# A change to a kernel

A Trainium2 kernel in raw Bass. Each change is traced through the code before it is run; then its result is given, and at the end why.

## The inputs

From the reference program:

~~~python
D_MODEL = 1024
BATCH = 1
SEQ = 256
DEPTH = 2
N_MIXERS = 2
N_META = 16
GDN_HEADS = 8
GDN_HEAD_DIM = 128
GDN_WIDTH = GDN_HEADS * GDN_HEAD_DIM
GDN_CONV = 4
CHUNK = 64
META_PAD = (-N_META) % CHUNK
SC_WIDTH = D_MODEL
SC_CONV = 3
D_FF = 2816
FFN_CONV = 3
N_LAYERS_A = (DEPTH + 1) // 2
N_LAYERS_B = DEPTH // 2
ALPHA = (2.0 * DEPTH) ** 0.25
BETA_INIT = (8.0 * DEPTH) ** -0.25
LN_EPS = 1e-5
RMS_EPS = 1e-6
L2_EPS = 1e-6
DEPTH_2 = 1
FOURIER_GROUPS = 4
FOURIER_WIDTH = D_MODEL // 2
FOURIER_GROUP_DIM = FOURIER_WIDTH // FOURIER_GROUPS
MLA_HEADS = 8
QK_NOPE_DIM = 64
QK_ROPE_DIM = 32
V_HEAD_DIM = (D_MODEL // 2) // MLA_HEADS
Q_LORA_RANK = 384
KV_LORA_RANK = 256
Q_BLOCK = 128
ROPE_THETA = 10000.0
NORM_EPS = 1e-6
N_ADA = 9
W_IN_COLS = FOURIER_WIDTH + Q_LORA_RANK + KV_LORA_RANK + QK_ROPE_DIM + 2 * D_MODEL
SPLIT_1 = FOURIER_WIDTH
SPLIT_2 = SPLIT_1 + Q_LORA_RANK
SPLIT_3 = SPLIT_2 + KV_LORA_RANK
SPLIT_4 = SPLIT_3 + QK_ROPE_DIM
_drawn_inputs = setup_inputs
def setup_inputs(seed=0):
    out = dict(first_inputs(seed))
    for name, value in second_inputs(seed + 1).items():
        if name != "x":
            out[name + "_2"] = value
    return out
def setup_inputs(seed=0):
    import zlib
    import numpy as np
    out = dict(_drawn_inputs(seed))
    spreads = {}
    factors = {'a_norm': 8.0,
     'ada_b_2': 4.644,
     'ffn1_norm_2': 8.0,
     'mix_norm_2': 8.0,
     'q_norm_2': 8.0,
     'w_q_up_2': 8.0,
     'kv_norm_2': 8.0,
     'w_kv_up_2': 4.573,
     'w_mla_out_2': 4.599,
     'ffn2_norm_2': 64.0,
     'final_norm_2': 8.847}
    for name, (base, spread) in spreads.items():
        noise = np.random.default_rng([zlib.crc32(name.encode()), seed]).standard_normal(out[name].shape)
        drawn = base * np.exp(spread * noise) if base else spread * noise
        out[name] = __import__('jax').numpy.asarray(drawn.astype(out[name].dtype))
    for name, factor in factors.items():
        out[name] = (out[name] * factor).astype(out[name].dtype)
    return out
~~~

## The kernel

This version passes the check below. Parts that the changes do not touch are left out, as marked.

~~~python
from contextlib import ExitStack
import numpy as np
import concourse.bass as bass
from concourse import mybir
F32 = mybir.dt.float32
F32R = mybir.dt.float32r
I32 = mybir.dt.int32
ALU = mybir.AluOpType
ACT = mybir.ActivationFunctionType
AX = mybir.AxisListType
P = 128
D = 1024
KT = D // P
SEQ = 256
META = 16
TOK = SEQ + META
D_FF = 2816
FT = D_FF // P
HEADS = 8
NBLK = 2 * HEADS + 1
MB = NBLK - 1
GROUPS = [(0, 4), (4, 4), (8, 4), (12, 4), (16, 1)]
ALPHA = (2.0 * 2) ** 0.25
LN_EPS, RMS_EPS, L2_EPS, NORM_EPS = 1e-5, 1e-6, 1e-6, 1e-6
SM_SCALE = 96 ** -0.5
PI_IN = float(np.nextafter(np.float32(np.pi), np.float32(0)))
TWO_PI = (6.28125, 0.0019350051879882812, 3.019916050e-7)
LEVELS = 7
META_LEVELS = 4
MERGES = [(l, g) for l in range(1, LEVELS) for g in range(len(GROUPS)) if l < META_LEVELS or g < 4]
MERGE_AT = {m: j for j, m in enumerate(MERGES)}
TURNS = [m for m in MERGES if (m[0] + 1, m[1]) in MERGE_AT]
TURN_AT = {m: j for j, m in enumerate(TURNS)}
# ... lines 34 to 37 left out
SLOTS = 4
SLOT_BLOCKS = FT // 2
U_V, U_Z = 2 * KT, 3 * KT
U_FIRST, U_NEXT = (U_V, U_V + 1, U_V + 2), U_V + 3
# ... lines 42 to 66 left out
HID_AT = {"up0": 0, "b_gate": FT, "up1": FT + KT, "up2": 2 * FT + KT, "up3": 3 * FT + KT}
SUMS_AT = {i: i * KT for i in range(8)}
X_LAT, X_UF, X_GA, X_Q, X_K, X_V, X_GB, X_GC, X_FO, X_MO, X_OUT = 1, 6, 10, 14, 17, 19, 20, 28, 32, 36, 40
RHS_AT = {"x": 0, "gdn": 8, "ln0": 16, "ln1": 24, "ln2": 32, "rms0": 40, "rms1": 48, "rms2": 56}
C_IDENT, C_MEAN, C_ONES, C_CAUSAL, C_CAUSAL_META, C_SAME_META, C_LEVEL = range(7)
# ... lines 72 to 93 left out
def build(nc, io):
    ctx = ExitStack()
    with ctx:
        sem = lambda name: ctx.enter_context(nc.semaphore(name))
        base = (nc.sbuf_base + 63) // 32 * 32
        spot = [base]
        def at(name, shape, dt, offset):
            return nc.alloc_sbuf_tensor_at(name, shape, dt, offset=offset)
        def new(name, shape, dt=F32):
            size = int(np.prod(shape[1:])) * 4
            spot[0] += (size + 31) // 32 * 32
            return at(name, shape, dt, spot[0] - (size + 31) // 32 * 32)
# ... lines 106 to 108 left out
        hf = new("hf", [P, KT, TOK])
        xb_at = spot[0]
        xb = new("xb", [P, KT, TOK])
        hhi = new("hhi", [P, KT, TOK], F32R)
        hlo_at = spot[0]
        hlo = new("hlo", [P, KT, TOK], F32R)
        sqb = at("sqb", [P, KT, TOK], F32, hlo_at)
        arena = spot[0]
# ... lines 117 to 119 left out
        ada_end = spot[0] + 8 * D * 4
        spot[0] = ada_end
        ring_at = spot[0]
        ring = new("ring", [P, 2, D])
        tb = new("tb", [P, 2, TOK])
        ab = new("ab", [P, 2, TOK])
        sb = new("sb", [P, 2, TOK])
        cm = new("cm", [P, N_CONST, P])
        vec = new("vec", [P, N_VEC])
        small = new("small", [P, 512])
        small_end = spot[0]
        spot[0] += 2 * SEQ * 4
        assert spot[0] <= nc.sbuf_usable_end, spot[0]
        spot[0] = arena
        kvq = new("kvq", [P, 24 * 2 * P])
        kvqm = new("kvqm", [P, 24 * META])
# ... lines 136 to 146 stand in the diff
        vn = at("vn", [P, HEADS, P], F32, ring_at + HEADS * P * 4)
        wab = at("wab", [P, KT, 2 * HEADS], F32, ring_at)
        never = at("never", [P, 2, P], F32, ring_at + 4096)
        abt = at("abt", [P, TOK], F32, ring_at + 1024)
        abm = at("abm", [P, P], F32, ring_at + 1024 + TOK * 4)
        spot[0] = arena
        krot = new("krot", [P, SEQ])
        lat = new("lat", [P, 5, SEQ])
        uf = new("uf", [P, 4, SEQ])
        dft = new("dft", [P, 5, SEQ])
# ... lines 157 to 163 left out
        rot = at("rot", [P, HEADS, SEQ], F32, ring_at)
        lsq = at("lsq", [P, 5, SEQ], F32, spot[0])
        fhi = new("fhi", [P, 4, SEQ], F32R)
        flo = new("flo", [P, 4, SEQ], F32R)
        assert spot[0] <= ring_at - SEQ * 4, (spot[0], ring_at)
        rt = at("rt", [P, SEQ], F32, ring_at - SEQ * 4)
        spot[0] = arena + SEQ * 4
        ohi = new("ohi", [P, 4, SEQ], F32R)
        olo = new("olo", [P, 4, SEQ], F32R)
        pr = at("pr", [P, 2, 2, SEQ], F32, ring_at)
        pt = at("pt", [P, 2, 2, SEQ], F32, ring_at + 4 * SEQ * 4)
        outb = at("outb", [P, KT, SEQ], F32, arena)
        cs = at("cs", [P, 2, SEQ], F32, small_end)
        pos = at("pos", [P, SEQ], I32, small_end)
        ps = [ctx.enter_context(nc.psum_tensor(f"ps{i}", [P, 512], F32)) for i in range(8)]
# ... lines 179 to 187 left out
        a_tap, a_conv, a_act = sem("a_tap"), sem("a_conv"), sem("a_act")
# ... lines 189 to 194 left out
        ident = cm[:, C_IDENT, :]
        ones = cm[:, C_ONES, :]
# ... lines 197 to 199 left out
        sq_gdn, mm_norm, cols_ready, d_diff, d_exp, m_ready = (sem(n) for n in ("sq_gdn", "mm_norm", "cols_ready", "d_diff", "d_exp", "m_ready"))
        mm_gb, mm_cb, mm_tr, tr_read, mm_x, x_ready, mm_y, tu_ready, gu0_ready, mm_t0, qg_ready = (sem(n) for n in ("mm_gb", "mm_cb", "mm_tr", "tr_read", "mm_x", "x_ready", "mm_y", "tu_ready", "gu0_ready", "mm_t0", "qg_ready"))
        gu_ready, mm_turn = sem("gu_ready"), sem("mm_turn")
        mm_v0, v0_read, vm_ready, mm_s0, mm_o0, s_ready = (sem(n) for n in ("mm_v0", "v0_read", "vm_ready", "mm_s0", "mm_o0", "s_ready"))
        mm_ks, r_ready, mm_vn, vn_ready, mm_ds, mm_o, o_read, og_ready = (sem(n) for n in ("mm_ks", "r_ready", "mm_vn", "vn_ready", "mm_ds", "mm_o", "o_read", "og_ready"))
# ... lines 205 to 228 left out
        def blocks_at(kind, b0, n):
            at_ = kind * MB * P + b0 * P
            return kvq[:, at_:at_ + n * P] if b0 < MB else kvqm[:, kind * P:(kind + 1) * P]
        def S_(i):
            return small[:, i * NBLK:(i + 1) * NBLK]
        def split_hi(act, t, s, blocks):
# ... lines 235 to 239 left out
            nc.scalar.activation(whi[:, s, 0:blocks * P], raw[:, s, 0:blocks * P], ACT.Copy).then_inc(hi_split, 1)
# ... lines 241 to 292 left out
        def _(pool):
            for g, (b0, n) in enumerate(GROUPS):
                pool.wait_ge(mm_cb, g + 1)
                pool.wait_ge(d_exp, 2 * g + 2)
                q_ = blocks_at(1, b0, n)
                nc.gpsimd.tensor_tensor(q_, q_, gt[:, b0:b0 + n, :].rearrange("p b t -> p (b t)"), ALU.mult).then_inc(qg_ready, 1)
# ... lines 299 to 309 left out
        def _(act):
            mine = Steps(act, act_step)
            def rhs_round(version, k, src, n):
                nc.scalar.activation(hhi[:, k, 0:n], src, ACT.Copy).then_inc(rhs_hi, 1)
            act.wait_ge(ang_ready, 1)
            nc.scalar.activation(cs[64:96, 1, :], tb[64:96, 1, 0:SEQ], ACT.Sin)
            nc.scalar.activation(cs[64:96, 0, :], ab[64:96, 1, 0:SEQ], ACT.Sin).then_inc(cs_ready, 1)
            for k in range(KT):
                act.wait_ge(ld_x, 16 * KT)
                rhs_round("x", k, hf[:, k, :], TOK)
            for s in range(SLOTS):
                split_hi(act, 0, s, KT)
            def a_silu(u, p):
# ... lines 323 to 328 stand in the diff
                    act.wait_ge(unit_done, u + 1)
                    if s > 1 or before:
                        act.wait_ge(a_act, u - 1)
                    nc.scalar.activation(tb[:, s % 2, :], ps[s][:, 0:TOK], ACT.Copy,
# ... lines 333 to 338 stand in the diff
            nc.scalar.activation(S_(4), S_(3), ACT.Exp, scale=-1.0).then_inc(g_act, 1)
            nc.scalar.activation(S_(5), S_(1), ACT.Exp, scale=-1.0).then_inc(g_act, 1)
            nc.scalar.activation(S_(6), vec[:, V_ALOG:V_ALOG + NBLK], ACT.Exp).then_inc(g_act, 1)
            act.wait_ge(g_act, 1)
            nc.scalar.activation(S_(4), S_(4), ACT.Ln, bias=1.0).then_inc(g_act, 1)
            a_kvq(1)
            act.wait_ge(g_dve, 2)
            nc.scalar.activation(S_(9), S_(7), ACT.Exp).then_inc(g_act, 1)
            nc.scalar.activation(S_(10), S_(10), ACT.Exp).then_inc(g_act, 1)
            nc.scalar.activation(S_(11), S_(8), ACT.Exp).then_inc(g_act, 1)
            with act.Fori(2, U_V // SLOTS) as i:
# ... lines 350 to 358 stand in the diff
                nc.scalar.activation(tb[:, s % 2, :], ps[s][:, 0:TOK], ACT.Copy, scale=col(u * 4 + (V_ACONV + 3))).then_inc(a_tap, 1)
                split_hi(act, u // SLOTS + 1, s, KT)
            for u in (*U_FIRST, U_NEXT):
                a_v(u)
                a_silu(u, u % 2)
            for g, (b0, n) in enumerate(GROUPS):
                act.wait_ge(d_diff, g + 1)
                nc.scalar.activation(ex[:, b0:b0 + n, :], ex[:, b0:b0 + n, :], ACT.Exp).then_inc(d_exp, 1)
                nc.scalar.activation(gt[:, b0:b0 + n, :], ps[4][:, 0:n * P].rearrange("p (b t) -> p b t", t=P), ACT.Exp).then_inc(d_exp, 1)
                if g < 4:
# ... lines 369 to 389 stand in the diff
                nc.scalar.activation(zs[:, u - U_Z, :], ps[s][:, TOK - N_A:TOK], ACT.Silu).then_inc(tiles_read, 1)
                split_hi(act, u // SLOTS + 1, s, KT)
            act.wait_ge(mm_v0, 1)
            nc.scalar.activation(vn[:, 7, :], ps[4][:, 0:P], ACT.Copy).then_inc(v0_read, 1)
            a_z(U_Z)
            for q in range(2):
                act.wait_ge(mm_s0, q + 1)
                nc.scalar.activation(st[:, 4 * q:4 * q + 4, :], ps[5 + q][:, :], ACT.Copy).then_inc(s_ready, 1)
            a_z(U_Z + 1)
            act.wait_ge(mm_o0, 1)
            nc.scalar.activation(ot[:, MB, :], ps[7][:, 0:P], ACT.Copy).then_inc(o_read, 1)
            for c in range(2):
                a_z(U_Z + 2 * c + 2)
                for q in range(2):
# ... lines 404 to 415 stand in the diff
                act.wait_ge(og_ready, h + 1)
                nc.scalar.activation(hhi[:, h, 0:N_A], ogb[:, h, :], ACT.Copy).then_inc(rhs_hi, 1)
            def act_splits(phase):
                def body(t, i, blocks):
                    for s in range(SLOTS):
                        split_hi(act, t + 1, s, blocks)
                steps(act, phase, body)
            def act_hidden(name, n, taps=None):
                def body(t, i, blocks):
                    for p in range(2):
# ... lines 426 to 428 left out
                        if taps is not None:
                            c = j + CONV_AT[name]
                            nc.scalar.activation(tb[:, p, 0:n], ps[s0][:, 0:n], ACT.Copy, scale=col(j * 3 + taps)).then_inc(f_tap, 1)
# ... lines 432 to 439 left out
                        nc.scalar.activation(ahi[:, j, 0:n], ab[:, p, 0:n], ACT.Copy).then_inc(hid_hi, 1)
                steps(act, PH[name], body)
            def act_square(m, n, src):
                nc.scalar.activation(sqb[:, m, 0:n], src[:, m, 0:n], ACT.Square).then_inc(sq_ready, 1)
            def act_norm(i, n, eps, shift, version=None, src=None, ready=None):
                mine(nc.scalar.activation(small[:, 314:315], eps_of(eps), ACT.Abs_reciprocal_sqrt))
                if src is not None:
                    for m in range(KT):
                        ready(m)
                        act_square(m, n, src)
                act.wait_ge(var_mm, i + 1)
                nc.scalar.activation(ab[:, 0, 0:n], ps[5][:, 0:n], ACT.Abs_reciprocal_sqrt, bias=eps_of(eps)).then_inc(guess_ready, 1)
                if version:
                    for m in range(KT):
                        act.wait_ge(y_ready, Y_AT[i] + m + 1)
                        nc.scalar.activation(hhi[:, m, 0:n], xb[:, m, 0:n], ACT.Identity, bias=shift(m)).then_inc(rhs_hi, 1)
# ... lines 456 to 461 left out
            def act_late_norm(i, which, version, ready, squares, left):
                for m in range(KT):
# ... lines 464 to 466 left out
                    nc.scalar.activation(hhi[:, m, 0:SEQ], hf[:, m, 0:SEQ], ACT.Copy, scale=a_of(which)(m)).then_inc(rhs_hi, 1)
                for m in left:
                    nc.scalar.activation(squares[:, m, 0:SEQ], hf[:, m, 0:SEQ], ACT.Square).then_inc(sq_ready, 1)
# ... lines 470 to 472 left out
            def act_hidden_late(name):
                def body(t, i, blocks):
                    for p in range(2):
# ... lines 476 to 482 left out
                        nc.scalar.activation(ahi[:, j, 0:SEQ], ab[:, p, 0:SEQ], ACT.Copy).then_inc(hid_hi, 1)
                steps(act, PH[name], body)
            def act_down_squares(name, i):
                def body(t, j, blocks):
                    for s in range(0, SLOTS, 2):
# ... lines 488 to 491 left out
                        nc.scalar.activation(sqb[:, m, 0:SEQ], hf[:, m, 0:SEQ], ACT.Square).then_inc(sq_ready, 1)
# ... lines 493 to 501 left out
            def b_cx(t, i, blocks):
                for p in range(2):
                    act.wait_ge(unit_done, t * SLOTS + (2 * p + 1))
                    act.wait_ge(tiles_read, t * SLOTS + (2 * p + SLOTS))
                    nc.scalar.activation(tb[:, p, 0:N_F0], ps[2 * p][:, 0:N_F0], ACT.Copy).then_inc(f_tap, 1)
                    split_hi(act, t + 1, 2 * p, blocks)
                    split_hi(act, t + 1, 2 * p + 1, blocks)
            def b_gate(t, i, blocks):
                for s in range(SLOTS):
                    split_hi(act, t + 1, s, blocks)
                    act.wait_ge(tiles_read, t * SLOTS + (SLOTS + s + 1))
                    nc.scalar.activation(ahi[:, i * SLOTS + s, 0:N_B], ab[:, s % 2, 0:N_B], ACT.Copy).then_inc(hid_hi, 1)
# ... lines 514 to 534 left out
            for u in range(X_GA):
                act.wait_ge(unit_done, MIX.first + u + 1)
                b_ = ps[u % SLOTS]
                if u == 0:
                    nc.scalar.activation(krot[64:96, :], b_[64:96, 0:SEQ], ACT.Copy).then_inc(tiles_read, 1)
                elif u < X_UF:
                    nc.scalar.activation(lat[:, u - X_LAT, :], b_[:, 0:SEQ], ACT.Copy).then_inc(tiles_read, 1)
                    act.wait_ge(tiles_read, SLOTS + MIX.first + u + 1)
                    nc.scalar.activation(lsq[:, u - X_LAT, :], lat[:, u - X_LAT, :], ACT.Square).then_inc(ls_sq, 1)
                else:
                    nc.scalar.activation(uf[:, u - X_UF, :], b_[:, 0:SEQ], ACT.Copy).then_inc(tiles_read, 1)
# ... lines 546 to 549 left out
            for j in range(5):
                act.wait_ge(lat_y, j + 1)
                nc.scalar.activation(lhi[:, j, :], lat[:, j, :], ACT.Copy, scale=col(V_QN + j)).then_inc(lat_hi, 1)
# ... lines 553 to 559 left out
            for j in range(4):
# ... lines 561 to 564 left out
                nc.scalar.activation(qt[0:96, 2 * j:2 * j + 2, :], ps[4 + j][0:96, :].rearrange("p (g n) -> p g n", n=SEQ), ACT.Copy).then_inc(q_read, 1)
            mix_splits(X_K, 3)
            for j in range(2):
# ... lines 568 to 571 left out
                nc.scalar.activation(vt[:, j, :], ps[4 + j][:, :], ACT.Copy).then_inc(v_read, 1)
# ... lines 573 to 575 left out
            for j in range(4):
                act.wait_ge(four1, j + 1)
                nc.scalar.activation(pf[:, j // 2, 2 * (j % 2):2 * (j % 2) + 2, :],
                                     ps[4 + j][:, :].rearrange("p (g n) -> p g n", n=SEQ), ACT.Copy).then_inc(pf_ready, 1)
            for u in range(X_GB + 2, X_GB + 4):
                gate_unit(u, u - X_GB + 4, ACT.Sigmoid)
            for g in range(4):
                act.wait_ge(four2, g + 1)
                nc.scalar.activation(fhi[:, g, :], ps[4 + g][:, 0:SEQ], ACT.Copy).then_inc(f_hi, 1)
            for u in range(X_GB + 4, X_GC):
                gate_unit(u, u - X_GB + 4, ACT.Sigmoid)
            for h in range(HEADS + 2):
                if h < HEADS:
# ... lines 589 to 591 left out
                    for c in range(2):
                        last = nc.scalar.activation(pr[:, h % 2, c, :], ps[4 + h % 2][:, c * SEQ:(c + 1) * SEQ], ACT.Exp,
                                                    scale=SM_SCALE, bias=small[:, 112 + 2 * h + c:113 + 2 * h + c],
# ... lines 595 to 600 left out
                if 0 <= h - 1 < HEADS:
# ... lines 602 to 605 left out
                    nc.scalar.activation(pt[:, g % 2, :, :], ps[6 + g % 2][:, :].rearrange("p (c n) -> p c n", n=SEQ), ACT.Copy).then_inc(t_read, 1)
                if h >= 2:
# ... lines 608 to 610 left out
                    nc.scalar.activation(ohi[half, g // 2, :], ps[6 + g % 2][half, 0:SEQ], ACT.Copy).then_inc(o_hi, 1)
            nc.scalar.activation(gates[:, 12:16, :], gates[:, 12:16, :], ACT.Sigmoid).then_inc(gates_ready, 1)
            for u in range(X_MO, X_OUT):
# ... lines 614 to 616 left out
                nc.scalar.activation(hhi[:, m:m + 2, 0:SEQ], xb[:, m:m + 2, 0:SEQ], ACT.Copy).then_inc(y_hi, 1)
            for u in range(X_OUT, MIX.units):
# ... lines 619 to 622 left out
                nc.scalar.activation(qt[:, u - X_OUT, :], hf[:, u - X_OUT, 0:SEQ], ACT.Square).then_inc(sq_ready, 1)
# ... lines 624 to 633 left out
        def _(dve):
# ... lines 635 to 644 left out
            def rhs_rest(version, k, src, n):
                dve.wait_ge(rhs_hi, RHS_AT[version] + k + 1)
                nc.vector.tensor_tensor(hlo[:, k, 0:n], src, hhi[:, k, 0:n], ALU.subtract).then_inc(rhs_ready, 1)
# ... lines 648 to 676 left out
            nc.vector.tensor_copy(abt[0:16, :], ps[7][0:16, 0:TOK]).then_inc(ab_ready, 1)
# ... lines 678 to 680 left out
            def conv(u, i, s):
                t_ = tb[:, s % 2, :]
                dve.wait_ge(a_tap, u + 1)
                for j, tap in enumerate((2, 1, 0)):
                    if j:
                        dve.wait_ge(a_conv, u * 2 + j)
                    nc.vector.scalar_tensor_tensor(t_[:, j + 1:TOK], ps[s][:, 0:TOK - 1 - j], col(u * 4 + (V_ACONV + tap)),
                                                   t_[:, j + 1:TOK], ALU.mult, ALU.add).then_inc(a_conv if j < 2 else tiles_read, 1)
# ... lines 689 to 704 left out
            nc.vector.tensor_tensor(S_(3), S_(3), S_(2), ALU.max).then_inc(g_dve, 1)
            dve.wait_ge(g_act, 4)
            step(nc.vector.scalar_tensor_tensor(S_(4), S_(2), 0.0, S_(4), ALU.max, ALU.add))
            nc.vector.scalar_tensor_tensor(S_(6), S_(4), -1.0, S_(6), ALU.mult, ALU.mult).then_inc(gl_ready, 1)
# ... lines 709 to 716 left out
            nc.vector.tensor_tensor(S_(10), S_(8), S_(7), ALU.subtract).then_inc(g_dve, 1)
# ... lines 718 to 720 left out
            with dve.Fori(2, U_V // SLOTS) as i:
                for s in range(SLOTS):
                    conv(i * SLOTS + s, i, s)
            for u in U_FIRST:
                d_v(u)
            dve.wait_ge(mm_norm, 1)
            dve.wait_ge(g_act, 7)
            nn = small[:, 320:320 + 2 * NBLK]
            step(nc.vector.tensor_scalar(nn, ps[7][:, 0:2 * NBLK], L2_EPS, None, ALU.add))
            rsqrt(small[:, 360:360 + 2 * NBLK], nn, 2 * NBLK, small[:, 400:400 + 2 * NBLK])
            rk, rq = small[:, 360:360 + NBLK], small[:, 360 + NBLK:360 + 2 * NBLK]
            mine(nc.vector.tensor_tensor(S_(12), rk, S_(2), ALU.mult))
            mine(nc.vector.tensor_scalar(S_(13), rq, float(P) ** -0.5, None, ALU.mult))
            step(nc.vector.tensor_tensor(S_(15), rk, S_(10), ALU.mult))
            nc.vector.scalar_tensor_tensor(S_(16), S_(12), -1.0, S_(9), ALU.mult, ALU.mult).then_inc(cols_ready, 1)
            d_v(U_NEXT)
            for g, (b0, n) in enumerate(GROUPS):
                w = n * P
                dve.wait_ge(mm_gb, g + 1)
                for j in range(n):
                    last = nc.vector.scalar_tensor_tensor(ex[:, b0 + j, :], ps[4][:, j * P:(j + 1) * P], S_(7)[:, b0 + j:b0 + j + 1],
                                                          never[:, int(b0 == MB), :], ALU.subtract, ALU.min)
# ... lines 743 to 745 left out
                for j in range(n):
                    b = b0 + j
                    nc.vector.scalar_tensor_tensor(bn[:, b, :], ps[6][:, j * P:(j + 1) * P], rk[:, b:b + 1], ex[:, b, :], ALU.mult, ALU.mult)
                    last = nc.vector.scalar_tensor_tensor(ca[:, b, :], ps[7][:, j * P:(j + 1) * P], rk[:, b:b + 1], ex[:, b, :], ALU.mult, ALU.mult)
# ... lines 750 to 754 left out
            for g, (b0, n) in enumerate(GROUPS):
                step(nc.vector.tensor_tensor(gu[:, b0:b0 + n, :], bn[:, b0:b0 + n, :], bcast(cm[:, C_PAIR, :], n), ALU.mult))
                nc.vector.tensor_tensor(gu[:, b0:b0 + n, :], gu[:, b0:b0 + n, :], bcast(ident, n), ALU.add).then_inc(gu0_ready, 1)
            def mask_x(m):
                (l, g), j = m, MERGE_AT[m]
                b0, n = GROUPS[g]
                dve.wait_ge(mm_x, j + 1)
                nc.vector.tensor_tensor(ex[:, b0:b0 + n, :], ps[j % 2][:, 0:n * P].rearrange("p (b t) -> p b t", t=P),
                                        bcast(cm[:, C_LEVEL + l, :], n), ALU.mult).then_inc(x_ready, 1)
            def add_y(m):
                (l, g), j = m, MERGE_AT[m]
# ... lines 766 to 772 stand in the diff
                mask_x(m)
            for m in MERGES[-2:]:
                add_y(m)
            dve.wait_ge(v0_read, 1)
            for h in range(HEADS):
                last = nc.vector.tensor_scalar(rr[:, h, :], ps[4][:, 0:P], vec[:, V_HEAD + h:V_HEAD + h + 1], None, ALU.mult)
            last.then_inc(vm_ready, 1)
            d_z(U_Z)
            d_z(U_Z + 1)
            for c in range(2):
                for q in range(2):
                    r = 2 * c + q
                    dve.wait_ge(mm_ks, r + 1)
                    for j in range(4):
                        h = 4 * q + j
                        b = 2 * h + c
                        last = nc.vector.scalar_tensor_tensor(rr[:, h, :], ps[4 + q][:, j * P:(j + 1) * P], S_(16)[:, b:b + 1],
                                                              blocks_at(2, b, 1), ALU.mult, ALU.add)
                    last.then_inc(r_ready, 1)
                d_z(U_Z + 2 * c + 2)
                d_z(U_Z + 2 * c + 3)
                if c == 0:
                    for q in range(2):
                        dve.wait_ge(mm_ds, q + 1)
                        dve.wait_ge(mm_o, q + 1)
                        for j in range(4):
                            h = 4 * q + j
                            last = nc.vector.scalar_tensor_tensor(st[:, h, :], st[:, h, :], S_(11)[:, 2 * h:2 * h + 1],
                                                                  ps[4 + q][:, j * P:(j + 1) * P], ALU.mult, ALU.add)
                        last.then_inc(s_ready, 1)
            d_z(U_Z + 6)
            dve.wait_ge(mm_norm, 2)
            nn = small[:, 320:320 + NBLK]
            step(nc.vector.tensor_tensor(nn, ps[7][:, 0:NBLK], S_(13), ALU.mult))
            step(nc.vector.tensor_tensor(nn, nn, S_(13), ALU.mult))
            step(nc.vector.tensor_scalar(nn, nn, 1.0 / P, RMS_EPS, ALU.mult, ALU.add))
            rsqrt(small[:, 360:360 + NBLK], nn, NBLK, small[:, 400:400 + NBLK])
            nc.vector.tensor_tensor(S_(12), small[:, 360:360 + NBLK], S_(13), ALU.mult).then_inc(cols_ready, 1)
            for g in (4, 0, 1, 2, 3):
                b0, n = GROUPS[g]
                dve.wait_ge(mm_gb, len(GROUPS) + (1 if g == 4 else g + 2))
                step(nc.vector.tensor_tensor(bn[:, b0:b0 + n, :], ot[:, b0:b0 + n, :],
                                             ps[[1, 2, 3, 4, 0][g]][:, 0:n * P].rearrange("p (b t) -> p b t", t=P), ALU.mult))
                if g == 4:
                    step(nc.vector.scalar_tensor_tensor(
                        ogb[:, :, 0:6], bn[:, MB, :].rearrange("p (h t) -> p h t", t=META)[:, :, META - 6:META],
# ... lines 819 to 827 left out
            def dve_ada(o, r):
                dve.wait_ge(ld_ada[r], (o // 2) * 16 + 16)
                nc.vector.scalar_tensor_tensor(ring[:, r, :], ring[:, r, :], 1.0, cb[:], ALU.mult, ALU.mult,
                                               accum_out=small[:, bass.ds(o + 440, 1)]).then_inc(ada_done, 1)
            def dve_residual(name, n, off):
# ... lines 833 to 837 left out
                def body(t, i, blocks, last=False):
                    for s in range(0, SLOTS, per):
                        m = i * (SLOTS // per) + s // per
                        dve.wait_ge(unit_done, t * SLOTS + (s + per))
                        nc.vector.scalar_tensor_tensor(xb[:, m, 0:n], hf[:, m, off:off + n], ALPHA, ps[s][:, 0:n],
                                                       ALU.mult, ALU.add).then_inc(tiles_read, per)
                        dve.wait_ge(tiles_read, t * SLOTS + (SLOTS + s + per))
                        nc.vector.tensor_tensor(sums[:, 0:n], sums[:, 0:n], xb[:, m, 0:n], ALU.add).then_inc(sum_ready, 1)
# ... lines 846 to 856 left out
            def dve_hidden(name, n, taps=None):
                def body(t, i, blocks):
                    for p in range(2):
                        s0, s1 = 2 * p, 2 * p + 1
                        j = i * 2 + p
                        if taps is not None:
                            c = j + CONV_AT[name]
                            dve.wait_ge(f_tap, c + 1)
                            nc.vector.scalar_tensor_tensor(tb[:, p, 0:n], ps[s0][:, 1:n + 1], col(j * 3 + (taps + 1)),
                                                           tb[:, p, 0:n], ALU.mult, ALU.add).then_inc(f_conv, 1)
                            dve.wait_ge(f_conv, c * 2 + 1)
                            nc.vector.scalar_tensor_tensor(tb[:, p, 0:n], ps[s0][:, 2:n + 2], col(j * 3 + (taps + 2)),
                                                           tb[:, p, 0:n], ALU.mult, ALU.add).then_inc(f_conv, 1)
# ... lines 870 to 880 left out
            def dve_norm(i, n, src, eps, gain, shift, version=None, dst=None, meanwhile=None):
# ... lines 882 to 892 left out
                dst = xb if dst is None else dst
                for m in range(KT):
                    nc.vector.scalar_tensor_tensor(dst[:, m, 0:n], src[:, m, 0:n], gain(m), y_, ALU.mult, ALU.mult).then_inc(y_ready, 1)
                if version:
                    for m in range(KT):
                        dve.wait_ge(rhs_hi, RHS_AT[version] + m + 1)
                        nc.vector.scalar_tensor_tensor(hlo[:, m, 0:n], xb[:, m, 0:n], shift(m), hhi[:, m, 0:n],
                                                       ALU.add, ALU.subtract).then_inc(rhs_ready, 1)
# ... lines 901 to 915 left out
            def b_cx(t, i, blocks):
                for p in range(2):
# ... lines 918 to 926 left out
                    nc.vector.scalar_tensor_tensor(xb[:, m, 0:N_B], tb[:, p, 1:N_B + 1], col(m * 3 + (V_BCONV + 1)),
                                                   xb[:, m, 0:N_B], ALU.mult, ALU.add).then_inc(f_conv, 1)
                    dve.wait_ge(f_conv, c * 2 + 2)
                    nc.vector.scalar_tensor_tensor(xb[:, m, 0:N_B], tb[:, p, 2:N_B + 2], col(m * 3 + (V_BCONV + 2)),
                                                   xb[:, m, 0:N_B], ALU.mult, ALU.add).then_inc(tiles_read, 2)
# ... lines 932 to 970 left out
            def gated_residual(t, i, blocks, per, gate, squares=None):
                for s in range(0, SLOTS, per):
                    m = i * (SLOTS // per) + s // per
                    dve.wait_ge(unit_done, t * SLOTS + (s + per))
                    nc.vector.scalar_tensor_tensor(hf[:, m, 0:SEQ], ps[s][:, 0:SEQ], small[:, bass.ds(m + gate * KT, 1)],
                                                   hf[:, m, 0:SEQ], ALU.mult, ALU.add).then_inc(tiles_read, per)
# ... lines 977 to 980 left out
            def add_squares(norm, m):
                dve.wait_ge(sq_ready, m + (norm * KT + 1))
                dve.wait_ge(sum_ready, m + (SUMS_AT[norm]))
                nc.vector.tensor_tensor(sums[:, 0:SEQ], sums[:, 0:SEQ], {4: xb, 6: qt}.get(norm, sqb)[:, m, 0:SEQ], ALU.add).then_inc(sum_ready, 1)
# ... lines 985 to 1001 left out
            def dve_hidden_late(name):
                def body(t, i, blocks):
                    for p in range(2):
# ... lines 1005 to 1015 left out
                        nc.vector.scalar_tensor_tensor(ab[:, p, 0:SEQ], ab[:, p, 0:SEQ], small[:, 304 + p:305 + p], sb[:, p, 0:SEQ],
                                                       ALU.add, ALU.mult).then_inc(tiles_read, 2)
# ... lines 1018 to 1104 left out
            for u in range(X_MO, X_OUT + 1):
                if u < X_OUT:
# ... lines 1107 to 1110 left out
                    nc.vector.tensor_tensor(xb[:, m:m + 2, 0:SEQ], xb[:, m:m + 2, 0:SEQ], t_, ALU.add).then_inc(tiles_read, 1)
                    mix_splits(u)
                if u > X_MO:
                    m = 2 * (u - 1 - X_MO)
                    dve.wait_ge(y_hi, u - X_MO)
                    nc.vector.tensor_tensor(hlo[:, m:m + 2, 0:SEQ], xb[:, m:m + 2, 0:SEQ], hhi[:, m:m + 2, 0:SEQ], ALU.subtract).then_inc(y_lo, 1)
# ... lines 1117 to 1124 left out
        def _(pe):
            def unit(t, s, blocks, n, rhi, rlo, out=None, first=True, last=True, k0=0, k_wait=None):
                pe.wait_ge(lo_split, t * SLOTS + (s + 1))
                if first:
                    pe.wait_ge(tiles_read, t * SLOTS + (s + 1))
                out = ps[s][:, 0:n] if out is None else out
                for k in range(blocks):
                    if k_wait is not None:
                        k_wait(k)
                    w = slice(k * P, (k + 1) * P)
                    nc.tensor.matmul(out, whi[:, s, w], rhi(k0 + k), start=first and k == 0, stop=False)
                    nc.tensor.matmul(out, whi[:, s, w], rlo(k0 + k), start=False, stop=False)
                    ins = nc.tensor.matmul(out, wlo[:, s, w], rhi(k0 + k), start=False, stop=last and k == blocks - 1)
                ins.then_inc(unit_done, 1)
            def first_step(t, n, version, norm=None):
# ... lines 1140 to 1148 left out
                for s in range(2):
                    for k in range(KT):
                        if s == 0:
                            pe.wait_ge(rhs_ready, RHS_AT[version] + k + 1)
                        ins = nc.tensor.matmul(ps[s][:, 0:n], whi[:, s, k * P:(k + 1) * P], hlo[:, k, 0:n], start=False, stop=k == KT - 1)
                    ins.then_inc(unit_done, 1)
                for s in range(2, SLOTS):
                    if s == {4: 3, 6: 2}.get(norm):
                        pe_norm(norm, SEQ)
                    unit(t, s, KT, n, lambda k: hhi[:, k, 0:n], lambda k: hlo[:, k, 0:n])
            def stream(phase, n, version=None, norm=None):
# ... lines 1160 to 1162 left out
                with pe.Fori(t0 + (1 if version else 0), t0 + phase.units // SLOTS) as t:
                    for s in range(SLOTS):
                        unit(t, s, KT, n, lambda k: hhi[:, k, 0:n], lambda k: hlo[:, k, 0:n])
            def one(u):
                a_unit(u // SLOTS, u % SLOTS)
            def a_unit(t, s):
                unit(t, s, KT, TOK, lambda k: hhi[:, k, 0:TOK], lambda k: hlo[:, k, 0:TOK])
            pe.wait_ge(ld_small, 48)
            pe.wait_ge(ld_x, 16 * KT)
            for k in range(KT):
                last = nc.tensor.matmul(ps[7][0:2 * HEADS, 0:TOK], wab[:, k, :], hf[:, k, :], start=k == 0, stop=k == KT - 1)
            last.then_inc(mm_ab, 1)
            first_step(0, TOK, "x")
# ... lines 1176 to 1181 left out
            one(SLOTS)
            one(SLOTS + 1)
            one(SLOTS + 2)
            pe.wait_ge(gl_ready, 1)
            g_ = S_(6)
            nc.tensor.matmul(ps[7][:, 64:64 + MB], cm[:, C_CAUSAL, :], g_[:, 0:MB], start=True, stop=True)
            nc.tensor.matmul(ps[7][:, 64 + MB:64 + NBLK], cm[:, C_CAUSAL_META, :], g_[:, MB:NBLK], start=True, stop=True)
            nc.tensor.matmul(ps[7][:, 96:96 + MB], ones, g_[:, 0:MB], start=True, stop=True)
            nc.tensor.matmul(ps[7][:, 96 + MB:96 + NBLK], cm[:, C_SAME_META, :], g_[:, MB:NBLK], start=True, stop=True).then_inc(mm_cum, 1)
            one(SLOTS + 3)
            with pe.Fori(2, U_V // SLOTS) as t:
                for s in range(SLOTS):
                    a_unit(t, s)
# ... lines 1195 to 1207 stand in the diff
                    last = nc.tensor.transpose(ps[bank][:, j * P:(j + 1) * P], S_(which)[:, b0 + j:b0 + j + 1].to_broadcast([P, P]), ident)
                return last
            pe.wait_ge(cols_ready, 1)
            for g, (b0, n) in enumerate(GROUPS):
                if g:
                    pe.wait_ge(m_ready, g)
                    pe.wait_ge(d_exp, 2 * g)
                spread(4, b0, n, 7).then_inc(mm_gb, 1)
                spread(5, b0, n, 12)
                for j in range(n):
                    b = b0 + j
                    nc.tensor.matmul(ps[6][:, j * P:(j + 1) * P], k_b(b), k_b(b), start=True, stop=True)
                    last = nc.tensor.matmul(ps[7][:, j * P:(j + 1) * P], k_b(b), q_b(b), start=True, stop=True)
# ... lines 1221 to 1234 stand in the diff
                pe.wait_ge(gu0_ready, g + 1)
                if g == 4:
                    pe.wait_ge(tu_ready, 1)
# ... lines 1238 to 1244 stand in the diff
                pe.wait_ge(tu_ready, g + 1 if l == 1 else len(GROUPS) + TURN_AT[l - 1, g] + 1)
                if j > 1:
                    pe.wait_ge(x_ready, j - 1)
                for b in range(b0, b0 + n):
                    last = nc.tensor.matmul(ps[j % 2][:, (b - b0) * P:(b - b0 + 1) * P], bn[:, b, :], gt[:, b, :], start=True, stop=True)
                last.then_inc(mm_x, 1)
            def y_mm(m):
# ... lines 1252 to 1261 stand in the diff
                b0, n = GROUPS[g]
                pe.wait_ge(gu_ready, MERGE_AT[m] + 1)
                if j > 2:
                    pe.wait_ge(tu_ready, len(GROUPS) + j - 2)
# ... lines 1266 to 1282 stand in the diff
            for q in range(2):
                nc.tensor.matmul(ps[5 + q][:, :], ktm[:, MB, :], rr[:, 4 * q:4 * q + 4, :], start=True, stop=True).then_inc(mm_s0, 1)
            one(U_Z + 1)
            pe.wait_ge(v0_read, 1)
            nc.tensor.matmul(ps[7][:, 0:P], vn[:, 7, :], ca[:, MB, :], start=True, stop=True).then_inc(mm_o0, 1)
            for c in range(2):
                for q in range(2):
                    pe.wait_ge(s_ready, 2 * c + q + 1)
                    for j in range(4):
                        h = 4 * q + j
                        last = nc.tensor.matmul(ps[4 + q][:, j * P:(j + 1) * P], k_b(2 * h + c), st[:, h, :], start=True, stop=True)
                    last.then_inc(mm_ks, 1)
                one(U_Z + 2 * c + 2)
                for q in range(2):
                    pe.wait_ge(r_ready, 2 * c + q + 1)
                    pe.wait_ge(o_read, 1 if c == 0 else 1 + q + 1)
                    for j in range(4):
                        h = 4 * q + j
                        last = nc.tensor.matmul(ps[6 + q][:, j * P:(j + 1) * P], gu[:, 2 * h + c, :], rr[:, h, :], start=True, stop=True)
                    last.then_inc(mm_vn, 1)
                one(U_Z + 2 * c + 3)
                for q in range(2):
                    pe.wait_ge(vn_ready, 2 * c + q + 1)
                    if c == 0:
                        for j in range(4):
                            h = 4 * q + j
                            last = nc.tensor.matmul(ps[4 + q][:, j * P:(j + 1) * P], ktm[:, 2 * h, :], vn[:, h, :], start=True, stop=True)
                        last.then_inc(mm_ds, 1)
                    for j in range(4):
                        h = 4 * q + j
# ... lines 1313 to 1323 stand in the diff
            for g in (4, 0, 1, 2, 3):
                spread([1, 2, 3, 4, 0][g], *GROUPS[g], 12).then_inc(mm_gb, 1)
            def down(name, n):
                t0 = PH[name].first // SLOTS
                def wait_for(h0, upto):
                    def k_wait(k):
                        if h0 + k in upto:
                            pe.wait_ge(hid_ready, HID_AT[name.replace("down", "up")] + h0 + k + 1)
                    return k_wait
                with pe.Fori(t0, t0 + PH[name].units // SLOTS) as t:
                    for s in range(SLOTS):
                        h0 = SLOT_BLOCKS * (s % 2)
                        unit(t, s, SLOT_BLOCKS, n, lambda k: ahi[:, k, 0:n], lambda k: alo[:, k, 0:n], out=ps[s - s % 2][:, 0:n],
                             first=s % 2 == 0, last=s % 2 == 1, k0=h0,
                             k_wait=wait_for(h0, range(FT)) if s < 2 else None)
# ... lines 1339 to 1358 left out
            with pe.Fori(t0, t0 + 2) as t:
                for s in range(SLOTS):
                    unit(t, s, KT, N_B, lambda k: ahi[:, k, 0:N_B], lambda k: alo[:, k, 0:N_B],
                         k_wait=None if s else lambda k: pe.wait_ge(hid_ready, HID_AT["b_gate"] + k + 1))
# ... lines 1363 to 1371 left out
            def mix_tile(u, version):
                def k_wait(k):
# ... lines 1374 to 1377 left out
                unit(M0 + u // SLOTS, u % SLOTS, KT, SEQ, lambda k: hhi[:, k, 0:SEQ], lambda k: hlo[:, k, 0:SEQ],
                     k_wait=k_wait if u in (0, X_OUT) else None)
# ... lines 1380 to 1607 left out
~~~

## The check

Each version is built for the chip and then run in the instruction-level simulator with its race detector on. The run must end, and the outputs must be finite and agree with the reference within bounds. A version can fail by a data race, a semaphore race, a deadlock, NaN or inf, wrong values, a read of memory that it has not written, or a refusal by the build. The simulator fills memory that was never written with NaN and refuses most reads of bytes that still belong to an earlier tile. The race detector takes semaphore waits and drains, with what follows from them, as order. Queue order serves between TensorE's matmuls and transposes, except in the row-tile case below; on another engine it does not order a compute instruction's write after an earlier compute instruction's read, whatever the distance. It also counts as data races, when nothing orders them, two engines on one PSUM bank and 32-partition quadrant, reads included; two matmuls from different row tiles of one tiling mode into one bank and quadrant; and two Pool instructions in which different Q7 cores both read or both write the same 16 partitions, the cores being counted from each operand's start partition. A wait on an engine's compute instruction covers its earlier compute instructions. Most reads of SBUF or PSUM bytes last written under another tensor's name are refused, padding included.

## Change 1, to the kernel above

~~~diff
--- before.py
+++ after.py
@@ -136,11 +136,13 @@
         zs = new("zs", [P, HEADS, N_A])
         gt = new("gt", [P, NBLK, P])
         bn = new("bn", [P, NBLK, P])
+        ex_at = spot[0]
         ex = new("ex", [P, NBLK, P])
         ca = new("ca", [P, NBLK, P])
         gu = new("gu", [P, NBLK, P])
         st = new("st", [P, HEADS, P])
         assert spot[0] <= ring_at
+        sqs = at("sqs", [P, 2 * NBLK, P], F32, ex_at)
         ktm = at("ktm", [P, NBLK, P], F32, xb_at)
         ot = gt
         rr = at("rr", [P, HEADS, P], F32, ring_at)
@@ -323,6 +325,9 @@
                 act.wait_ge(tiles_read, u + (SLOTS + 1))
                 nc.scalar.activation(kvq[:, bass.ds(u * 256, 256)], tb[:, p, META:TOK], ACT.Silu)
                 nc.scalar.activation(kvqm[:, bass.ds(u * META, META)], tb[:, p, 0:META], ACT.Silu).then_inc(a_act, 1)
+            sqs_flat = sqs[:].rearrange("p b t -> p (b t)")
+            def a_square(u):
+                nc.scalar.activation(sqs_flat[:, bass.ds(u * 256, 256)], kvq[:, bass.ds(u * 256, 256)], ACT.Square).then_inc(sq_gdn, 1)
             def a_kvq(i, before=True):
                 for s in range(SLOTS):
                     u = i * SLOTS + s
@@ -333,6 +338,8 @@
                                          scale=col(u * 4 + (V_ACONV + 3))).then_inc(a_tap, 1)
                     if s or before:
                         a_silu(u - 1, (s - 1) % 2)
+                    if s > 1 or before:
+                        a_square(u - 2)
                     split_hi(act, i + 1, s, KT)
             a_kvq(0, before=False)
             act.wait_ge(g_dve, 1)
@@ -350,9 +357,9 @@
                 a_kvq(i)
             a_silu(U_V - 1, 1)
             act.wait_ge(a_act, U_V)
-            for kind, dst in enumerate((ex, ca)):
-                nc.scalar.activation(dst[:, 0:MB, :], blocks_at(kind, 0, MB).rearrange("p (b t) -> p b t", t=P), ACT.Square)
-                nc.scalar.activation(dst[:, MB, :], blocks_at(kind, MB, 1), ACT.Square).then_inc(sq_gdn, 1)
+            a_square(U_V - 2)
+            a_square(U_V - 1)
+            nc.scalar.activation(sqs_flat[:, 2 * MB * P:2 * NBLK * P], kvqm[:, 0:2 * P], ACT.Square).then_inc(sq_gdn, 1)
             def a_v(u):
                 s = u % SLOTS
                 act.wait_ge(unit_done, u + 1)
@@ -369,21 +376,25 @@
                     u = U_NEXT + 1 + g
                     a_v(u)
                     a_silu(u, u % 2)
+            def turned_rows(f):
+                g, kind = f // 2, f % 2
+                b0, n = GROUPS[g]
+                act.wait_ge(mm_tr, f + 1)
+                for j in range(n):
+                    b = b0 + j
+                    last = nc.scalar.activation(blocks_at(2, b, 1) if kind else ktm[:, b, :], ps[4][:, j * P:(j + 1) * P], ACT.Copy,
+                                                scale=S_(2 if kind else 15)[:, b:b + 1])
+                last.then_inc(tr_read, 1)
             for g, (b0, n) in enumerate(GROUPS):
-                for kind, (dst, scales) in enumerate([(lambda b: ktm[:, b, :], 15), (lambda b: blocks_at(2, b, 1), 2)]):
-                    act.wait_ge(mm_tr, 2 * g + kind + 1)
-                    for j in range(n):
-                        last = nc.scalar.activation(dst(b0 + j), ps[2 * (g % 2) + kind][:, j * P:(j + 1) * P], ACT.Copy,
-                                                    scale=S_(scales)[:, b0 + j:b0 + j + 1])
-                    last.then_inc(tr_read, 1)
-            act.wait_ge(qg_ready, len(GROUPS))
-            for g, (b0, n) in enumerate(GROUPS):
+                act.wait_ge(qg_ready, g + 1)
                 act.wait_ge(mm_t0, g + 1)
                 nc.scalar.activation(gt[:, b0:b0 + n, :], ps[4 + g % 4][:, 0:n * P].rearrange("p (b t) -> p b t", t=P), ACT.Copy).then_inc(tu_ready, 1)
             for j, (l, g) in enumerate(TURNS):
                 b0, n = GROUPS[g]
                 act.wait_ge(mm_turn, j + 1)
                 nc.scalar.activation(gt[:, b0:b0 + n, :], ps[5 + j % 3][:, 0:n * P].rearrange("p (b t) -> p b t", t=P), ACT.Copy).then_inc(tu_ready, 1)
+                if j < 2 * len(GROUPS):
+                    turned_rows(j)
             def a_z(u):
                 s = u % SLOTS
                 act.wait_ge(unit_done, u + 1)
@@ -404,12 +415,16 @@
                     act.wait_ge(mm_vn, 2 * c + q + 1)
                     nc.scalar.activation(vn[:, 4 * q:4 * q + 4, :], ps[6 + q][:, :], ACT.Copy).then_inc(vn_ready, 1)
                 a_z(U_Z + 2 * c + 3)
+                if c:
+                    act.wait_ge(o_read, 3)
+                    nc.scalar.activation(ex[:, MB, :], ot[:, MB, :], ACT.Square)
+                    nc.scalar.activation(ex[:, 0:MB:2, :], ot[:, 0:MB:2, :], ACT.Square).then_inc(sq_gdn, 1)
                 for q in range(2):
                     act.wait_ge(mm_o, 2 * c + q + 1)
                     nc.scalar.activation(ot[:, 8 * q + c:8 * q + 8:2, :],
                                          ps[6 + q][:, :].rearrange("p (b t) -> p b t", t=P), ACT.Copy).then_inc(o_read, 1)
             act.wait_ge(o_read, 5)
-            nc.scalar.activation(ex[:], ot[:], ACT.Square).then_inc(sq_gdn, 1)
+            nc.scalar.activation(ex[:, 1:MB:2, :], ot[:, 1:MB:2, :], ACT.Square).then_inc(sq_gdn, 1)
             a_z(U_Z + 6)
             a_z(U_Z + 7)
             for h in range(HEADS):
@@ -766,7 +781,7 @@
                 b0, n = GROUPS[g]
                 dve.wait_ge(mm_y, j + 1)
                 nc.vector.tensor_tensor(gu[:, b0:b0 + n, :], gu[:, b0:b0 + n, :],
-                                        ps[2 + j % 3][:, 0:n * P].rearrange("p (b t) -> p b t", t=P), ALU.add).then_inc(gu_ready, 1)
+                                        ps[2 + j % 2][:, 0:n * P].rearrange("p (b t) -> p b t", t=P), ALU.add).then_inc(gu_ready, 1)
             for j, m in enumerate(MERGES):
                 if j > 1:
                     add_y(MERGES[j - 2])
@@ -1195,13 +1210,21 @@
             k_b = lambda b: blocks_at(0, b, 1)
             q_b = lambda b: blocks_at(1, b, 1)
             v_b = lambda b: blocks_at(2, b, 1)
-            for u in U_FIRST:
-                one(u)
-            for i, sq in enumerate((ex, ca)):
-                pe.wait_ge(sq_gdn, i + 1)
-                for b in range(NBLK):
-                    last = nc.tensor.matmul(ps[7][:, i * NBLK + b:i * NBLK + b + 1], sq[:, b, :], ones[:, 0:1], start=True, stop=True)
-            last.then_inc(mm_norm, 1)
+            def token_sum(src, i, to):
+                return nc.tensor.matmul(ps[7][:, to:to + 1], src[:, i, :], ones[:, 0:1], start=True, stop=True)
+            for j, u in enumerate(U_FIRST):
+                def sums_between(k):
+                    if j < 2:
+                        pe.wait_ge(sq_gdn, KT * j + k + 1)
+                        for c in range(2):
+                            b = 2 * k + c
+                            last = token_sum(sqs, j * MB + b, j * NBLK + b)
+                    elif k == 0:
+                        pe.wait_ge(sq_gdn, U_V + 1)
+                        for kind in range(2):
+                            last = token_sum(sqs, 2 * MB + kind, kind * NBLK + MB)
+                        last.then_inc(mm_norm, 1)
+                unit(u // SLOTS, u % SLOTS, KT, TOK, lambda k: hhi[:, k, 0:TOK], lambda k: hlo[:, k, 0:TOK], k_wait=sums_between)
             one(U_NEXT)
             def spread(bank, b0, n, which):
                 for j in range(n):
@@ -1221,14 +1244,12 @@
                 last.then_inc(mm_cb, 1)
                 if g < 4:
                     one(U_NEXT + 1 + g)
-            pe.wait_ge(a_act, 3 * KT)
-            for g, (b0, n) in enumerate(GROUPS):
-                for kind, x_b in enumerate((k_b, v_b)):
-                    if g > 1:
-                        pe.wait_ge(tr_read, 2 * (g - 2) + kind + 1)
-                    for j in range(n):
-                        last = nc.tensor.transpose(ps[2 * (g % 2) + kind][:, j * P:(j + 1) * P], x_b(b0 + j), ident)
-                    last.then_inc(mm_tr, 1)
+            def turn_rows(f):
+                b0, n = GROUPS[f // 2]
+                pe.wait_ge(tr_read, f) if f else pe.wait_ge(a_act, 3 * KT)
+                for j in range(n):
+                    last = nc.tensor.transpose(ps[4][:, j * P:(j + 1) * P], (v_b if f % 2 else k_b)(b0 + j), ident)
+                last.then_inc(mm_tr, 1)
             pe.wait_ge(m_ready, len(GROUPS))
             pe.wait_ge(d_exp, 2 * len(GROUPS))
             for g, (b0, n) in enumerate(GROUPS):
@@ -1238,7 +1259,6 @@
                 for j in range(n):
                     last = nc.tensor.transpose(ps[4 + g % 4][:, j * P:(j + 1) * P], gu[:, b0 + j, :], ident)
                 last.then_inc(mm_t0, 1)
-            pe.wait_ge(tr_read, 2 * len(GROUPS))
             def x_mm(m):
                 (l, g), j = m, MERGE_AT[m]
                 b0, n = GROUPS[g]
@@ -1252,10 +1272,10 @@
                 (l, g), j = m, MERGE_AT[m]
                 b0, n = GROUPS[g]
                 pe.wait_ge(x_ready, j + 1)
-                if j > 2:
-                    pe.wait_ge(gu_ready, j - 2)
+                if j > 1:
+                    pe.wait_ge(gu_ready, j - 1)
                 for b in range(b0, b0 + n):
-                    last = nc.tensor.matmul(ps[2 + j % 3][:, (b - b0) * P:(b - b0 + 1) * P], ex[:, b, :], gu[:, b, :], start=True, stop=True)
+                    last = nc.tensor.matmul(ps[2 + j % 2][:, (b - b0) * P:(b - b0 + 1) * P], ex[:, b, :], gu[:, b, :], start=True, stop=True)
                 last.then_inc(mm_y, 1)
             def turn(m):
                 (l, g), j = m, TURN_AT[m]
@@ -1266,17 +1286,19 @@
                 for b in range(b0, b0 + n):
                     last = nc.tensor.transpose(ps[5 + j % 3][:, (b - b0) * P:(b - b0 + 1) * P], gu[:, b, :], ident)
                 last.then_inc(mm_turn, 1)
-            pe.wait_ge(tu_ready, len(GROUPS))
             for j, m in enumerate(MERGES):
                 if j > 1:
                     y_mm(MERGES[j - 2])
                 if j > 2 and MERGES[j - 3] in TURN_AT:
                     turn(MERGES[j - 3])
+                    if TURN_AT[MERGES[j - 3]] < 2 * len(GROUPS):
+                        turn_rows(TURN_AT[MERGES[j - 3]])
                 x_mm(m)
             for m in MERGES[-2:]:
                 y_mm(m)
             pe.wait_ge(gu_ready, len(MERGES))
             pe.wait_ge(qg_ready, len(GROUPS))
+            pe.wait_ge(tr_read, 2 * len(GROUPS))
             nc.tensor.matmul(ps[4][:, 0:P], gu[:, MB, :], v_b(MB), start=True, stop=True).then_inc(mm_v0, 1)
             one(U_Z)
             pe.wait_ge(vm_ready, 1)
@@ -1313,11 +1335,21 @@
                         nc.tensor.matmul(ps[6 + q][:, j * P:(j + 1) * P], st[:, h, :], q_b(2 * h + c), start=True, stop=False)
                         last = nc.tensor.matmul(ps[6 + q][:, j * P:(j + 1) * P], vn[:, h, :], ca[:, 2 * h + c, :], start=False, stop=True)
                     last.then_inc(mm_o, 1)
-            one(U_Z + 6)
-            pe.wait_ge(sq_gdn, 3)
-            for b in range(NBLK):
-                last = nc.tensor.matmul(ps[7][:, b:b + 1], ex[:, b, :], ones[:, 0:1], start=True, stop=True)
-            last.then_inc(mm_norm, 1)
+            def sums_among(k):
+                if k == 1:
+                    pe.wait_ge(o_read, 5)
+                    pe.wait_ge(sq_gdn, U_V + 2)
+                    token_sum(ex, MB, MB)
+                if k > 0:
+                    token_sum(ex, 2 * (k - 1), 2 * (k - 1))
+                if k == KT - 1:
+                    token_sum(ex, MB - 2, MB - 2)
+                    pe.wait_ge(sq_gdn, U_V + 3)
+                    for b in range(1, MB, 2):
+                        last = token_sum(ex, b, b)
+                    last.then_inc(mm_norm, 1)
+            u = U_Z + 6
+            unit(u // SLOTS, u % SLOTS, KT, TOK, lambda k: hhi[:, k, 0:TOK], lambda k: hlo[:, k, 0:TOK], k_wait=sums_among)
             one(U_Z + 7)
             pe.wait_ge(tiles_read, SLOTS + U_Z + KT)
             pe.wait_ge(cols_ready, 2)
~~~

### Trace

1. The hunks in order.
- `sqs`, [P, 34, P], laid over `ex` and `ca`.
- ACT: `a_square(u)` writes `sqs` from `kvq` and increments `sq_gdn`.
- `a_kvq` calls `a_square(u - 2)`. After the loop come squares 14 and 15 and one over `kvqm`.
- ACT: `turned_rows(f)` reads ps[4] (formerly ps[0..3]). It is moved behind the turn copies, for j < 10. The `gt` copies wait for `qg_ready` g + 1, not 5.
- ACT: the output squares are split in two, `sq_gdn` 18 and 19.
- DVE: `add_y` reads ps[2 + j%2].
- PE: the norm sums go inside units 16 to 18 by `k_wait`.
- PE: `turn_rows(f)` transposes into ps[4]. The waits `tr_read` 10 and `tu_ready` 5 before the merges are removed, and `tr_read` 10 moves before `mm_v0`.
- PE: `y_mm` uses two banks, and the output sums go inside unit U_Z + 6.

2. `sqs` layout. U_V = 16. For u = 0, flat 0:256 is blocks 0 and 1; u = 8 starts at 2048, which is block 16; u = 15 ends at 4096. Meta fills 4096:4352, which is blocks 32 and 33. The size is 34·128 floats, exactly `ex` (17 blocks) plus `ca` (17), both multiples of 32 bytes, so nothing beyond them is touched. Reads go through the name `sqs`, all written by ACT. Later `ex` and `ca` are written under their own names by DVE, which has passed `dve.wait_ge(mm_norm, 1)`.

3. Does each square read a finished silu? At u = 2: `act.wait_ge(a_act, 1)`, then square(0). At u = 4: `a_act` ≥ 3, square(2). At u = 15: `a_act` ≥ 14, square(13). The wait and the square share the condition `s > 1 or before`. Squares 14 and 15 and the meta square follow `act.wait_ge(a_act, U_V)`. That gives 16 squares, then increment 17, all from ACT.

4. PE sums. For unit 16, k = 0 waits for `sq_gdn` 1 and sums blocks 0 and 1 into columns 0 and 1; k = 7 waits for 8. Unit 17, k = 7 waits for 16 and fills columns 31 and 32. Unit 18, k = 0 waits for 17, fills columns 16 and 33 and raises `mm_norm`. Could this overwrite ps[7] while DVE still reads the cumulative sums? Unit 16 first waits for `tiles_read` 17, so conv(12) is finished. DVE issues that conv in its Fori, after the g_dve step that follows the cumulative-sum arithmetic, and a wait on an engine's compute instruction covers its earlier compute instructions. Is there a cycle? Squares up to 15 need convs up to 15 and units up to 15, all issued earlier, and the splits for units 16 to 19 are issued in `a_kvq(3)`. No cycle. The open accumulation is in ps[0..2] and the sums in ps[7]. The Trainium skill's PSUM page says a `first_mm` clears bits in its own bank only, so the unit keeps its partial sum.

5. `gt` copies with `qg_ready` g + 1: Pool's instruction g reads only blocks of group g, and the copy of g writes only those. Pool increments in group order. The per-group wait is enough.

6. ps[0..3] before the first merges. The removed transposes used to sit behind `a_act` 24. Now `x_mm` of merge 0 writes ps[0], last used by unit 20. It waits for `tu_ready` 1, which ACT gives after `a_silu(23)`, itself behind `tiles_read` 28. So all convs on ps[0..3] are finished, and the wait on ACT carries that order.

7. Merge order: MERGES begins (1,0), (1,1), (1,2), (1,3), (1,4), (2,0). The PE loop runs:
- j = 0: x_mm(0), waits `tu_ready` 1.
- j = 1: x_mm(1), `tu_ready` 2.
- j = 2: y_mm(0), waits `x_ready` 1; x_mm(2), `tu_ready` 3 and `x_ready` 1.
- j = 3: y_mm(1), `x_ready` 2; turn(0), `gu_ready` 1, into ps[5]; then turn_rows(0) into ps[4]; only after these x_mm(3), `tu_ready` 4.

8. ps[4] at turn_rows(0). Who used it last? `mm_t0` wrote ps[4 + g % 4]: banks 4, 5, 6, 7, 4. So g = 4 put its transpose in ps[4][:, 0:128], and ACT reads it with `ps[4 + g % 4][:, 0:n * P]`, raising `tu_ready` to 5. turn_rows(0) takes the other arm of `pe.wait_ge(tr_read, f) if f else pe.wait_ge(a_act, 3 * KT)`. `a_act` 24 comes from `a_silu(23)`, which ACT issues before the `gt` copies, so it says nothing about them.

9. Does another wait supply the order? PE has seen at most `tu_ready` 3 by then. turn(0) waits only for `gu_ready` 1, since `if j > 2` is false. `gu_ready` 1 and `x_ready` come from DVE's `add_y` and `mask_x`, which wait for `mm_y` and `mm_x`, PE's own increments. None of these DVE lines waits for ACT's fifth copy. `gu0_ready` precedes that copy. The removed `pe.wait_ge(tu_ready, len(GROUPS))` was the line that ordered it. So PE's transposes into ps[4][:, 0:512] and ACT's read of ps[4][:, 0:128] have no order between them: the same bytes, and the same bank and quadrants. The PSUM page also says the hardware does not arbitrate such a pair.

10. Could the turn banks share the fault? turn(0) uses ps[5], behind `tu_ready` 2 from x_mm(1). turn(1) uses ps[6], behind `tu_ready` 3. turn(2), at j = 5, uses ps[7], behind `tu_ready` 4 from x_mm(3). Only bank 4, used twice by `mm_t0`, is bare.

11. Later turn_rows: f = 1 waits for `tr_read` 1, f = 9 for 9. ACT's turned_rows(f) follows its turn copy f, and PE issues turn f before turn_rows f. TURNS has more than 10 entries (5 for l = 1, 5 for l = 2, then more), so all 10 run and `tr_read` 10 before `mm_v0` is reachable. V is rewritten in place only after `mm_tr`.

12. `y_mm` on two banks: merge j waits for `gu_ready` j - 1, which is add_y(j - 2), the last reader of that bank. At j = 2 that is 1. PE's loop trip 4 issues y_mm(2) while DVE has add_y(0) in its trip 2, so no cycle forms.

13. Output squares: `o_read` 3 covers MB and the even blocks, giving `sq_gdn` 18; `o_read` 5 covers the odd ones, giving 19. In `sums_among`, k = 1 waits for `o_read` 5 before ps[7] is written, so ACT's copy out of ps[7] is finished. k = 1 to 7 sum MB and the even blocks 0 to 12, then 14 and the odd blocks. All 17 columns are filled.

14. Weighing: the layouts, counts and other banks hold. The one fault is the write of ps[4] by turn_rows(0) against ACT's fifth `gt` copy, unordered on every schedule. A detector that takes order from semaphores should report it even when ACT happens to be early. The forecast is a data race on ps[4].

Verdict before the run: it fails with a data race (chance of passing: 5 in 100).

### Result

The version failed with a data race.

~~~text
PsumBankConflict: PSUM bank conflict (core 0): PE WRITE(ps4) and the earlier Activation READ(ps4) both use PSUM bank 4, partitions 0-31, and nothing orders them: the earlier instruction is Activation instruction #149 and engine PE is only synchronized with Activation instructions through #147.
Prior Instruction I-1261 : ACT Activation wait:S[mm_t0]>=5 out=[dt.float32@gt_70_set+2048:[[2176, 128], [1, 128]]] in=[dt.float32@ps4_set:[[512, 128], [1, 128]], 0, 1, 0] func=ActivationFunctionType.Copy  update:S[tu_ready]++1
Current Instruction I-6506 :  PE Matmult wait:S[a_act]>=24 out=[dt.float32@ps4_set:[[512, 128], [1, 128]]] in=[dt.float32@cm_64_set:[[1664, 128], [1, 128]], dt.float32@kvq_67_set:[[6144, 128], [1, 128]]] start_tensor_calc=True stop_tensor_calc=True is_transpose=True tile_size=(128, 128) tile_position=(0, 0) 
~~~

## Trying a fix

Steps 8 and 9 found this race: Activation #149, I-1261, is the fifth `gt` copy, reading ps4 after `mm_t0` 5; PE I-6506 is the first transpose of `turn_rows(0)`, waiting only for `a_act` 24. PE's bound #147 is the third copy, `tu_ready` 3. The repair must supply `tu_ready` 5.

~~~diff
--- before.py
+++ after.py
@@ -1246,4 +1246,6 @@
                     one(U_NEXT + 1 + g)
             def turn_rows(f):
+                if f == 0:
+                    pe.wait_ge(tu_ready, len(GROUPS))
                 b0, n = GROUPS[f // 2]
                 pe.wait_ge(tr_read, f) if f else pe.wait_ge(a_act, 3 * KT)
~~~

Waiting for `tu_ready` 5 puts the fifth copy out of ps[4] before `turn_rows(0)`; later calls keep their `tr_read` waits. No cycle forms: that copy needs only `mm_t0` 5 and `qg_ready` 5, and PE issues all five `mm_t0` groups before the merges. Banks 5 to 7 are covered by `tu_ready` 2 to 4. The remaining risk is a later fault that the first message hid, in the output squares or sums, whose counts hold when recounted. Chance of passing: 88 in 100.

The patched version passed the check.

The pass confirms the patch in the simulator; the patched version was not run on a chip. `tu_ready` 5 is the very increment of ps[4]'s last reader, so the patch cures the race. PE now reaches x_mm(3) only after the fifth copy, where `tu_ready` 4 sufficed in change 1. The run shows no hidden fault in the output squares or sums. No other printed place needs mending.

## Why change 1 failed

The deciding rule is in the Trainium skill's PSUM page and in the check: two engines on one bank and quadrant must be ordered. Before the change, `pe.wait_ge(tu_ready, len(GROUPS))` stood in front of the merges, and the K and V transposes used ps[0..3], not ps[4]. By that page a collision corrupts data, so on a chip the result could be wrong, with an error status, when the two overlap; it was not run there.

The trace in hindsight. Steps 8 and 9 decided it, and the verdict of step 9, that no DVE wait brings in the fifth copy, is confirmed by the message. The patched version's pass settles, for the simulator, the doubts closed in steps 2 to 7 and 10 to 13: the `sqs` overlay, sums inside open units, two `y_mm` banks and the split output squares. Step 4 leaned partly on left-out DVE lines for the readers of the cumulative sums in ps[7]; step 11's V rewrite order also passed.

To carry over. When work moves into a PSUM bank and a blanket wait is deleted, find the bank's last use by each other engine, wrap-around such as `4 + g % 4` included, and check that a remaining wait, directly or through another engine, reaches the increment of that use or of a later compute instruction of its engine; an earlier one is not enough.
